# A change to a kernel

A Trainium2 kernel in Tile. Each change is traced through the code before it is run; then its result is given, and at the end why.

## The inputs

From the reference program:

~~~python
D_MODEL = 1024
BATCH = 1
SEQ = 256
DEPTH = 2
RET_HEAD_DIM = 128
RET_WIDTH = D_MODEL // 2
RET_HEADS = RET_WIDTH // RET_HEAD_DIM
HGRN_HEAD_DIM = 128
HGRN_WIDTH = D_MODEL - RET_WIDTH
HGRN_HEADS = HGRN_WIDTH // HGRN_HEAD_DIM
MIX_WIDTH = RET_WIDTH + HGRN_WIDTH
IN_WIDTHS = [RET_WIDTH] * 4 + [HGRN_WIDTH] * 5
IN_COLS = sum(IN_WIDTHS)
RET_CHUNK = 128
HGRN_CHUNK = 64
ROPE_BASE = 10000.0
N_EXPERTS = 16
CAPACITY_FACTOR = 2
EXPERT_FF = 1024
NORM_EPS = 1e-6
GRID_W = 64
CTX_LEN = 256
N_MIXERS = 2
N_POOL_GROUPS = 4
POOL_WINDOWS = (2, 4, 8, 16)
POOL_GROUP_DIM = D_MODEL // N_POOL_GROUPS
HEAD_DIM = 128
N_Q_HEADS = D_MODEL // HEAD_DIM
N_KV_HEADS = 2
Q_PER_KV = N_Q_HEADS // N_KV_HEADS
QKV_DIM = (N_Q_HEADS + 2 * N_KV_HEADS) * HEAD_DIM
ROPE_THETA = 10000.0
Q_BLOCK = 128
D_FF = 4 * D_MODEL
N_MOD = 6
EPS = 1e-6
N_POOL_LAYERS = (DEPTH + 1) // 2
N_ATTN_LAYERS = DEPTH // 2
_drawn_inputs = setup_inputs
def setup_inputs(seed=0):
    out = dict(first_inputs(seed))
    for name, value in second_inputs(seed + 1).items():
        if name != "x":
            out[name + "_2"] = value
    return out
def setup_inputs(seed=0):
    import zlib
    import numpy as np
    out = dict(_drawn_inputs(seed))
    spreads = {}
    factors = {'ret_norm_g': 3.622,
     'hgrn_norm_g': 3.33,
     'lower_bounds': 7.72,
     'norm2_g': 2.814,
     'final_norm_g': 2.946,
     'g_mix_pre_2': 3.313,
     'g_mlp_post_2': 2.847,
     'g_q_2': 8.0,
     'g_k_2': 8.0,
     'g_mix_post_2': 5.041,
     'pool_scale_2': 2.768}
    for name, (base, spread) in spreads.items():
        noise = np.random.default_rng([zlib.crc32(name.encode()), seed]).standard_normal(out[name].shape)
        drawn = base * np.exp(spread * noise) if base else spread * noise
        out[name] = __import__('jax').numpy.asarray(drawn.astype(out[name].dtype))
    for name, factor in factors.items():
        out[name] = (out[name] * factor).astype(out[name].dtype)
    return out
~~~

## The kernel

This version passes the check below. Parts that the changes do not touch are left out, as marked.

~~~python
from contextlib import ExitStack
import numpy as np
import concourse.bass as bass
import concourse.tile as tile
from concourse import mybir
from concourse.masks import make_identity
from concourse._compat import with_exitstack
F32 = mybir.dt.float32
F32R = mybir.dt.float32r
U8 = mybir.dt.uint8
AF = mybir.ActivationFunctionType
ALU = mybir.AluOpType
AX = mybir.AxisListType
P = 128
T = 256
D = 1024
KT = D // P
DEPTH = 2
HEADS = 4
NE = 16
CAP = 32
EPS = 1e-6
# ... lines 23 to 29 stand in the diff
               ("mlp_post", 16), ("pool_scale", 8), ("ret", 8), ("hgrn", 8), ("lower", 8), ("b_ada", 96), ("cond", 16)):
    COLS[_n] = (_at, _at + _w)
    _at += _w
NCOLS = _at
def rr(ap):
    return ap.bitcast(F32R)
@with_exitstack
def tile_two_blocks(ctx: ExitStack, tc: tile.TileContext, ap, out, taps=None, stop=None):
    nc = tc.nc
    PE, ACT, DVE, POOL, SP = nc.tensor, nc.scalar, nc.vector, nc.gpsimd, nc.sync
    cst = ctx.enter_context(tc.tile_pool(name="cst", bufs=1))
    ring = ctx.enter_context(tc.tile_pool(name="ring", bufs=RING))
    wsp = ctx.enter_context(tc.tile_pool(name="wsp", bufs=3))
    wk = ctx.enter_context(tc.tile_pool(name="wk", bufs=1))
    sm = ctx.enter_context(tc.tile_pool(name="sm", bufs=2))
    psb = ctx.enter_context(tc.tile_pool(name="psb", bufs=2, space=bass.MemoryType.PSUM))
    psm = ctx.enter_context(tc.tile_pool(name="psm", bufs=4, space=bass.MemoryType.PSUM))
    counter = [0]
    def nm(s):
        counter[0] += 1
        return f"{s}_{counter[0]}"
    def w8(tag):
        return wk.tile([P, 2048], F32, tag=tag, name=nm(tag))
    def w4(tag):
        return wk.tile([P, 1024], F32, tag=tag, name=nm(tag))
    def small(n, tag, dt=F32, parts=P, bufs=2):
        return sm.tile([parts, n], dt, tag=tag, name=nm(tag), bufs=bufs)
    def big():
        return psb.tile([P, 1024], F32, tag="big", name=nm("big"))
    def med():
        return psm.tile([P, 512], F32, tag="med", name=nm("med"))
    def tap(name, t):
        if taps is not None and name in taps:
            SP.dma_start(taps[name], t)
    def slab(src, n=1024, **split):
        t = ring.tile([P, 1024], F32, tag="slab", name=nm("slab"))
        v = t[:, :n]
        if split:
            v = v.rearrange("p (a b) -> p a b", **split)
        SP.dma_start(v, src)
        return t
    def split(t):
        hi = wsp.tile([P, 1024], F32, tag="wh", name=nm("wh"))
        ACT.copy(rr(hi), t)
        lo = wsp.tile([P, 1024], F32, tag="wl", name=nm("wl"))
        DVE.tensor_tensor(rr(lo), t, hi, op=ALU.subtract)
# ... lines 76 to 78 left out
    def split_k1(w, k):
        return split(slab(w[k * P:(k + 1) * P, :]))
    def mm3(ps, a, b, first, last, fresh=True):
# ... lines 82 to 106 left out
    mod = cst.tile([P, DEPTH, 2, 48], F32, name="mod")
    lbc = cst.tile([P, 2, HEADS], F32, name="lbc")
    def col(name, i, n):
        a = COLS[name][0] + i
        return cols[:, a:a + n]
# ... lines 112 to 117 left out
    def rstd_of(src, n, junk):
        ss = small(1, "ss")
        ACT.activation(junk[:, :n], src, AF.Square, accum_out=ss)
        return rsqrt(ss, 1, n)
    def normalize(src, dst, junk):
        for tt in range(2):
            r = rstd_of(src[:, tt, :], D, junk)
            DVE.tensor_scalar(dst[:, tt, :], src[:, tt, :], r, None, op0=ALU.mult)
    def transposed(src, ks, evac):
        ks = list(ks)
        for i in range(0, len(ks), 2):
            ps = med()
            for j, k in enumerate(ks[i:i + 2]):
                for tt in range(2):
                    PE.transpose(ps[:, j * T + tt * P:j * T + (tt + 1) * P], src(tt, k), ident)
            for j, k in enumerate(ks[i:i + 2]):
                evac(k, ps[:, j * T:(j + 1) * T])
# ... lines 135 to 140 left out
    def xT_pair():
        H = wk.tile([P, KT, T], F32, tag="xh", name=nm("xh"))
        L = wk.tile([P, KT, T], F32, tag="xl", name=nm("xl"))
        return H, L
# ... lines 145 to 151 left out
    def rows(c, tag):
        r = w4(tag)
        for half in range(2):
            ps = med()
            for j in range(4):
                k = half * 4 + j
                PE.matmul(ps[:, j * P:(j + 1) * P], c[:, k:k + 1].to_broadcast([P, P]), ident, start=True, stop=True)
            ACT.copy(r[:, half * 512:(half + 1) * 512], ps)
        return r
    def out_linear(acc, w, H, L):
        for kk in range(KT):
            wh, wl = split_k1(w, kk)
            for tt in range(2):
                a = (H[:, kk, tt * P:(tt + 1) * P], L[:, kk, tt * P:(tt + 1) * P])
                for half in range(2):
                    o = half * 512
                    mm3(acc[tt][:, o:o + 512], a, (wh[:, o:o + 512], wl[:, o:o + 512]), kk == 0, kk == KT - 1)
    def lower_bounds():
        a, b = col("lower", 0, 4), col("lower", 4, 4)
        m = small(4, "lbm")
        DVE.tensor_tensor(m, a, b, op=ALU.max)
        e = small(8, "lbe")
        DVE.tensor_tensor(e[:, 0:4], a, m, op=ALU.subtract)
        DVE.tensor_tensor(e[:, 4:8], b, m, op=ALU.subtract)
        ACT.activation(e, e, AF.Exp)
        s = small(4, "lbs")
        DVE.tensor_tensor(s, e[:, 0:4], e[:, 4:8], op=ALU.add)
        DVE.reciprocal(s, s)
        DVE.tensor_tensor(e[:, 0:4], e[:, 0:4], s, op=ALU.mult)
        DVE.tensor_tensor(e[:, 4:8], e[:, 4:8], s, op=ALU.mult)
# ... lines 182 to 188 stand in the diff
        normalize(h, xn.rearrange("p (a d) -> p a d", a=2), junk)
# ... lines 190 to 199 stand in the diff
                    kk = k2 * 2 + k
                    first, last = kk == 0, kk == KT - 1
                    if token:
                        for tt in range(2):
                            a = (xh[:, kk, tt * P:(tt + 1) * P], xl[:, kk, tt * P:(tt + 1) * P])
                            mm3(out_ps[tt], a, (wh[:, k * 512:(k + 1) * 512], wl[:, k * 512:(k + 1) * 512]), first, last)
                    else:
# ... lines 207 to 212 stand in the diff
        q2, kd = QD[:, :1024], QD[:, 1024:]
        ps = chunk(4, False)
        sg = w4("w5")
        for i in range(2):
            sl = slice(i * 512, (i + 1) * 512)
            ACT.activation(sg[:, sl], ps[:, sl], AF.Sigmoid)
            DVE.scalar_tensor_tensor(q2[:, sl], ps[:, sl], QS, sg[:, sl], op0=ALU.mult, op1=ALU.mult)
        for d in range(2):
# ... lines 221 to 223 left out
            for i in range(2):
                sl = slice(i * 512, (i + 1) * 512)
                ACT.activation(f[:, sl], ps[:, sl], AF.Sigmoid)
                ACT.activation(kf[:, sl], ps[:, sl], AF.Sigmoid, scale=-1.0)
            if l > 0:
                for i in range(HEADS):
                    sl = slice(i * T, (i + 1) * T)
                    DVE.tensor_scalar(f[:, sl], f[:, sl], lbc[:, 1, i:i + 1], lbc[:, 0, i:i + 1], op0=ALU.mult, op1=ALU.add)
                    DVE.tensor_scalar(kf[:, sl], kf[:, sl], lbc[:, 1, i:i + 1], None, op0=ALU.mult)
        DVE.tensor_tensor(kd, KKv[:, 0, :], KKv[:, 1, :], op=ALU.add)
        DVE.tensor_tensor(QQv[:, 1, :], q2, FB2[:, :1024], op=ALU.mult)
        DVE.tensor_tensor(QQv[:, 0, :], q2, FB2[:, 1024:], op=ALU.mult)
        def lvl(t, b, start, n):
            base = t[:, start:start + 1]
            p0 = list(list(base.ap)[0])
            return bass.AP(base.tensor, base.offset, [p0, [2 * b, n // (2 * b)], [1024 + b, 2], [1, b]])
        ST = w8("d2").rearrange("p (s h t) -> p s h t", s=2, h=HEADS)
        def scores(lhs, rhs, mask):
            for tt in range(2):
                ps = med()
                for i in range(HEADS):
                    o = i * T + tt * P
                    PE.matmul(ps[:, i * P:(i + 1) * P], lhs[:, o:o + P], rhs(o), start=True, stop=True)
                dst = ST[:, tt, :, tt * P:(tt + 1) * P]
                src = ps.rearrange("p (h t) -> p h t", h=HEADS)
                if mask is None:
                    ACT.copy(dst, src)
# ... lines 251 to 257 stand in the diff
            return kb
        def double(b, tf, tb, n):
            nb = 1024 // (2 * b)
            QP, QSv = (QQv[:, d, :].rearrange("p (n c i) -> p n c i", c=2, i=b) for d in (1, 0))
            KS, KP = (KKv[:, d, :].rearrange("p (n c i) -> p n c i", c=2, i=b) for d in (0, 1))
            tfv = tf.rearrange("p (n c) -> p n c", c=2)
            tbv = tb.rearrange("p (n c) -> p n c", c=2)
            def upd(x, y):
                DVE.tensor_tensor(x, x, y.to_broadcast([P, nb, b]), op=ALU.mult)
            upd(QP[:, :, 1, :], tfv[:, :, 0:1])
            upd(KS[:, :, 0, :], tfv[:, :, 1:2])
# ... lines 269 to 292 stand in the diff
                    o = i * T + tt * P
                    PE.matmul(ps[:, i * P:(i + 1) * P], kb[:, o:o + P], lvl(QQ, b, o, P), start=True, stop=True)
                dst = ST[:, tt, :, tt * P:(tt + 1) * P]
                src = ps.rearrange("p (h t) -> p h t", h=HEADS)
                if n == 0:
                    ACT.copy(dst, src)
                else:
                    DVE.copy_predicated(dst, masks[:, n, :].unsqueeze(1).to_broadcast([P, HEADS, P]), src)
            state = double(b, state[0], state[1], n)
            if n == 0:
                scores(kd, lambda o: q2[:, o:o + P], 0)
        for a, lhs, rhs in ((0, KKv[:, 0, :], QQv[:, 1, :]), (1, KKv[:, 1, :], QQv[:, 0, :])):
            ps = med()
            for i in range(HEADS):
                o, u = i * T + a * P, i * T + (1 - a) * P
                PE.matmul(ps[:, i * P:(i + 1) * P], lhs[:, o:o + P], rhs[:, u:u + P], start=True, stop=True)
            ACT.copy(ST[:, a, :, (1 - a) * P:(2 - a) * P], ps.rearrange("p (h t) -> p h t", h=HEADS))
        def evac2(ps2, dst, silu):
            for tt in range(2):
                sl = slice(tt * 512, (tt + 1) * 512)
                if silu:
                    s = w4("w5")
                    ACT.activation(s[:, :512], ps2[tt], AF.Sigmoid)
                    DVE.tensor_tensor(dst[:, sl], ps2[tt], s[:, :512], op=ALU.mult)
                else:
                    ACT.copy(dst[:, sl], ps2[tt])
        QK = w8("d5")
        for d in range(2):
            ps2 = chunk(d, True)
            for tt in range(2):
                pv = ps2[tt].rearrange("p (h c i) -> p h c i", h=HEADS, c=2)
                t = w4("w5")
                t1 = t[:, :512].rearrange("p (h c i) -> p h c i", h=HEADS, c=2)
                t2 = t[:, 512:].rearrange("p (h c i) -> p h c i", h=HEADS, c=2)
                for c in range(2):
                    cs, sn = (rot[:, tt, x, :].unsqueeze(1).to_broadcast([P, HEADS, 64]) for x in range(2))
# ... lines 329 to 334 left out
        for d in range(2):
            def put(k, ps, d=d):
                ACT.copy(QT[:, d * 1024 + k * T:d * 1024 + (k + 1) * T], ps)
# ... lines 338 to 350 left out
        rgs, hi, hgs = w4("w2"), w4("w1"), w4("w3")
# ... lines 352 to 355 left out
        for tt in range(2):
# ... lines 357 to 363 left out
            ss = small(4, "ss4")
            DVE.tensor_reduce(ss, sq[:, :512].rearrange("p (h d) -> p h d", h=HEADS), axis=AX.X, op=ALU.add)
            r = rsqrt(ss, 4, P)
            o = RH[:, tt * 512:(tt + 1) * 512]
            DVE.tensor_tensor(o.rearrange("p (h d) -> p h d", h=HEADS), ps.rearrange("p (h d) -> p h d", h=HEADS),
                              r.unsqueeze(2).to_broadcast([P, HEADS, P]), op=ALU.mult)
            DVE.tensor_tensor(o, o, rgs[:, tt * 512:(tt + 1) * 512], op=ALU.mult)
        for tt in range(2):
            ps = med()
            for i in range(HEADS):
                for st in range(2):
                    PE.matmul(ps[:, i * P:(i + 1) * P], ST[:, st, i, tt * P:(tt + 1) * P],
                              hi[:, st * 512 + i * P:st * 512 + (i + 1) * P], start=st == 0, stop=st == 1)
            sq = w4("w5")
            r = rstd_of(ps, 512, sq)
            DVE.scalar_tensor_tensor(RH[:, 1024 + tt * 512:1024 + (tt + 1) * 512], ps, r, hgs[:, tt * 512:(tt + 1) * 512],
                                     op0=ALU.mult, op1=ALU.mult)
        mh, ml = xT_pair()
        def gain(k):
            return col("ret", l * 4 + k, 1) if k < 4 else col("hgrn", l * 4 + k - 4, 1)
        def src(tt, k):
            o = (k // 4) * 1024 + tt * 512 + (k % 4) * P
            return RH[:, o:o + P]
        transposed(src, range(KT), to_hl(mh, ml, gain))
        acc = [big(), big()]
        out_linear(acc, w_out, mh, ml)
        for tt in range(2):
# ... lines 391 to 397 stand in the diff
        xT = wk.tile([P, KT, T], F32, tag="xh", name=nm("xh"))
        def put(k, ps):
            ACT.activation(xT[:, k, :], ps, AF.Copy, scale=col("norm2", l * 8 + k, 1))
        transposed(lambda tt, k: xnv[:, tt, k * P:(k + 1) * P], range(KT), put)
        wr = small(KT * NE, "wr", bufs=1).rearrange("p (k e) -> p k e", k=KT)
        POOL.dma_start(wr, ap["w_router"][l].rearrange("(k p) e -> p k e", p=P))
        aff = small(2 * NE, "aff").rearrange("p (a e) -> p a e", a=2)
        lg = med()
        for tt in range(2):
            for k in range(KT):
                PE.matmul(lg[:, tt * NE:(tt + 1) * NE], xT[:, k, tt * P:(tt + 1) * P], wr[:, k, :], start=k == 0, stop=k == KT - 1)
        lgv = lg[:, :2 * NE].rearrange("p (a e) -> p a e", a=2)
        mx = small(2, "mx")
        DVE.tensor_reduce(mx, lgv, axis=AX.X, op=ALU.max)
        DVE.tensor_tensor(aff, lgv, mx.unsqueeze(2).to_broadcast([P, 2, NE]), op=ALU.subtract)
        ACT.activation(aff, aff, AF.Exp)
        se = small(2, "se")
        DVE.tensor_reduce(se, aff, axis=AX.X, op=ALU.add)
        DVE.reciprocal(se, se)
        DVE.tensor_tensor(aff, aff, se.unsqueeze(2).to_broadcast([P, 2, NE]), op=ALU.mult)
        pa = med()
        for tt in range(2):
            PE.transpose(pa[:NE, tt * P:(tt + 1) * P], aff[:, tt, :], ident)
        rt = w4("w3")
        work, chosen, pos = (rt[:NE, i * T:(i + 1) * T] for i in range(3))
        ACT.copy(work, pa[:NE, :T])
        m8 = small(8, "m8", parts=NE)
        for _ in range(CAP // 8):
            DVE.max(m8, work)
            DVE.match_replace(work, m8, work, -1.0)
        DVE.tensor_scalar(chosen, work, 0.0, None, op0=ALU.is_lt)
        DVE.tensor_tensor_scan(pos, chosen, zrow, 0.0, op0=ALU.add, op1=ALU.add)
        DVE.tensor_tensor(pos, pos, chosen, op=ALU.mult)
        pp = med()
        for tt in range(2):
# ... lines 433 to 436 left out
        for tt in range(2):
            o = one[:, tt * 512:(tt + 1) * 512]
            DVE.tensor_tensor(rr(o).rearrange("p (e s) -> p e s", e=NE), iota.unsqueeze(1).to_broadcast([P, NE, CAP]),
                              posT[:, tt * NE:(tt + 1) * NE].unsqueeze(2).to_broadcast([P, NE, CAP]), op=ALU.is_equal)
        xh8, xl8 = w8("d3"), w8("d5")
        ACT.copy(rr(xh8), xn)
        DVE.tensor_tensor(rr(xl8), xn, xh8, op=ALU.subtract)
        xe = [w8("d0"), w8("d1")]
        for k in range(KT):
            ps = med()
            for tt in range(2):
                for i, x in enumerate((xh8, xl8)):
                    o = tt * D + k * P
                    PE.matmul(ps, rr(x[:, o:o + P]), rr(one[:, tt * 512:(tt + 1) * 512]), start=tt == 0 and i == 0, stop=tt == 1 and i == 1)
            dst = xe[k // 4][:, (k % 4) * 512:(k % 4 + 1) * 512]
            g = col("norm2", l * 8 + k, 1)
            if k % 2:
                ACT.activation(dst, ps, AF.Copy, scale=g)
            else:
                DVE.tensor_scalar(dst, ps, g, None, op0=ALU.mult)
        for tt in range(2):
            DVE.tensor_tensor(gat[:, tt * 512:(tt + 1) * 512].rearrange("p (e s) -> p e s", e=NE),
                              one[:, tt * 512:(tt + 1) * 512].rearrange("p (e s) -> p e s", e=NE),
                              aff[:, tt, :].unsqueeze(2).to_broadcast([P, NE, CAP]), op=ALU.mult)
        pg = w4("w2")
        for i in range(2):
            ps = med()
            for j in range(2):
                g = i * 2 + j
# ... lines 466 to 471 stand in the diff
                for half in range(2):
                    for j in range(4):
                        PE.matmul(dst[32 * j:32 * j + 32, half * 512:(half + 1) * 512], act(k, j), sl[j][:, half * 512:(half + 1) * 512],
                                  start=k == 0, stop=k == KT - 1, skip_group_check=True)
        for g in range(4):
            def xe_l(k8, j):
                o = (k8 % 4) * 512 + (4 * g + j) * CAP
# ... lines 479 to 484 stand in the diff
                sl = slice(half * 512, (half + 1) * 512)
# ... lines 486 to 491 stand in the diff
            hT = w4("w5")
            for i in range(2):
                ps = med()
                for j in range(4):
                    o = (i * 4 + j) * P
                    PE.transpose(ps[:, j * P:(j + 1) * P], hid[:, o:o + P], ident)
                ACT.copy(hT[:, i * 512:(i + 1) * 512], ps)
            Y = big()
            expert_mm(Y, ap["w_down"], lambda f, j: hT[:, f * P + j * 32:f * P + (j + 1) * 32], g)
            ye = w4("t0")
            for half in range(2):
                sl = slice(half * 512, (half + 1) * 512)
                ACT.copy(ye[:, sl], Y[:, sl])
                for tt in range(2):
# ... lines 506 to 513 stand in the diff
        cc = col("cond", 0, 16).rearrange("p (k r) -> p k r", r=2)
        sg = small(16, "scs").rearrange("p (k r) -> p k r", r=2)
        ACT.activation(sg, cc, AF.Sigmoid)
        DVE.tensor_tensor(sc[:, :, 0:2], cc, sg, op=ALU.mult)
        for third in range(3):
            ps = med()
            for k in range(KT):
                s = [slab(ap["w_ada"][l, k * P:(k + 1) * P, third * 2048 + i * 1024:third * 2048 + (i + 1) * 1024]) for i in range(2)]
# ... lines 522 to 527 stand in the diff
                PE.transpose(pt[:, i * P:(i + 1) * P], t[:, i * P:(i + 1) * P], ident)
            pv = pt.rearrange("p (i j c) -> p j i c", i=4, j=4)
# ... lines 530 to 535 stand in the diff
        return g
    def gate_rows(l, r, c, post, tag):
# ... lines 538 to 547 stand in the diff
    def add_normed(x, tt, y, grow, junk):
        r = rstd_of(y, D, junk)
        t = junk
        for half in range(2):
# ... lines 552 to 591 stand in the diff
                ps = med()
                for g2 in range(2):
                    g = half * 2 + g2
                    for k in range(2):
                        kk = 2 * g + k
                        a = (dh[:, kk, tt * P:(tt + 1) * P], dl[:, kk, tt * P:(tt + 1) * P])
                        o = (2 * g2 + k) * 256
                        wh, wl = wp[half]
# ... lines 600 to 607 stand in the diff
            wh, wl = split_k2(ap["w_mlp_in"][l], k2, c)
            for k in range(2):
                kk = k2 * 2 + k
                for f in range(4):
                    o = k * 512 + f * P
                    mm3(ph[f // 2][:, (f % 2) * T:(f % 2 + 1) * T], (wh[:, o:o + P], wl[:, o:o + P]), (H[:, kk, :], L[:, kk, :]), kk == 0, kk == KT - 1, f % 2 == 0)
        hh, hl = w4(tg[0]), w4(tg[1])
        for i in range(2):
            sl = slice(i * 512, (i + 1) * 512)
            r, sq = small(512, "relu", bufs=1), small(512, "relu2", bufs=1)
            ACT.activation(r, ph[i], AF.Relu)
            DVE.tensor_tensor(sq, r, r, op=ALU.mult)
            ACT.copy(rr(hh[:, sl]), sq)
            DVE.tensor_tensor(rr(hl[:, sl]), sq, hh[:, sl], op=ALU.subtract)
        return hh, hl
    def mlp_out_mm(ps, hid, w, tt, half, f, first, last):
        hh, hl = hid
        o, u = f * T + tt * P, half * 512
        mm3(ps, (hh[:, o:o + P], hl[:, o:o + P]), (w[0][:, u:u + 512], w[1][:, u:u + 512]), first, last)
    def mlp_lat(l, H, L, tags):
        acc = [big(), big()]
        def out_part(c, hid):
            for f in range(4):
                w = split_k1(ap["w_mlp_out"][l], c * 4 + f)
                for tt in range(2):
                    for half in range(2):
                        mlp_out_mm(acc[tt][:, half * 512:(half + 1) * 512], hid, w, tt, half, f, c == 0 and f == 0, c == 7 and f == 3)
        prev = None
        for c in range(8):
            hid = mlp_in(l, c, H, L, tags[c % 2])
            if prev is not None:
                out_part(c - 1, prev)
            prev = hid
        out_part(7, prev)
        return acc
    ctx_x = ctx_acc = None
    kvc = cst.tile([P, 4, T], F32, name="kvc")
    def qkv_chunk(H, L, c):
        out_ps = [med(), med()]
# ... lines 647 to 663 left out
    def rope(src, nh, tt, dst, junk):
# ... lines 665 to 667 left out
        t1, t2 = view(junk[:, :n]), view(junk[:, 512:512 + n])
        s, d = view(src), view(dst)
        for c in range(2):
            cs, sn = (axial[:, tt, x, :].rearrange("p (a i) -> p a i", a=2).unsqueeze(1).to_broadcast([P, nh, 2, 32]) for x in range(2))
# ... lines 672 to 675 left out
    def ctx_kv(H, L, tg):
        ps2 = qkv_chunk(H, L, 2)
        kn = w4(tg)
        for tt in range(2):
            head_norm(ps2[tt], 2, 1, kn[:, tt * 256:(tt + 1) * 256], kn[:, 512:])
            ACT.copy(kvc[:, 2 + tt, :], ps2[tt][:, 256:])
        def put(k, ps):
            ACT.copy(kvc[:, k, :], ps)
        transposed(lambda tt, k: kn[:, tt * 256 + k * P:tt * 256 + (k + 1) * P], range(2), put)
    def attention(x):
        l = 1
        H, L = modulated(x, l, 0, 0, "mix_pre", w8("d0"), w4("w5"))
# ... lines 688 to 694 left out
        for c in (2, 0, 1):
# ... lines 696 to 699 left out
            for tt in range(2):
                junk = w4("w5")
# ... lines 702 to 706 left out
            def put(k, ps):
                ACT.copy(kTv[:, k, T:] if c == 2 else qTv[:, c * 4 + k, :], ps)
            transposed(lambda tt, k: qn[:, tt * n + k * P:tt * n + (k + 1) * P], range(nh), put)
        oh, ol = xT_pair()
        for i in range(8):
            kv = i // 4
            pT = w8("d2" if i % 2 else "d3").rearrange("p (k t) -> p k t", k=4, t=512)
            pr = w4("w2" if i % 2 else "w3")
            for tt in range(2):
                ps = med()
                PE.matmul(ps, qTv[:, i, tt * P:(tt + 1) * P], kTv[:, kv, :], start=True, stop=True)
                mx = small(2, "amx", bufs=4)
                DVE.tensor_reduce(mx[:, 0:1], ps, axis=AX.X, op=ALU.max)
                DVE.tensor_scalar(mx[:, 1:2], mx[:, 0:1], -QS, None, op0=ALU.mult)
                se = small(2, "ase", bufs=4)
                pv = pr[:, tt * 512:(tt + 1) * 512]
                ACT.activation(pv, ps, AF.Exp, bias=mx[:, 1:2], scale=QS, accum_out=se[:, 0:1])
                DVE.reciprocal(se[:, 1:2], se[:, 0:1])
                DVE.tensor_scalar(pv, pv, se[:, 1:2], None, op0=ALU.mult)
                pt = med()
                for k in range(4):
                    PE.transpose(pt[:, k * P:(k + 1) * P], pv[:, k * P:(k + 1) * P], ident)
                ACT.copy(pT[:, :, tt * P:(tt + 1) * P], pt.rearrange("p (k t) -> p k t", k=4))
            po = med()
            for k in range(4):
                PE.matmul(po[:, :T], Vv[:, k, kv * P:(kv + 1) * P], pT[:, k, :T], start=k == 0, stop=k == 3)
            ACT.copy(rr(oh[:, i, :]), po[:, :T])
            DVE.tensor_tensor(rr(ol[:, i, :]), po[:, :T], oh[:, i, :], op=ALU.subtract)
        grow = gate_rows(l, 0, 2, "mix_post", "w0")
        acc = [big(), big()]
# ... lines 737 to 804 stand in the diff
    c = {}
    half = 64
    inv = (np.float32(10000.0) ** (-np.arange(half, dtype=f) / f(half))).astype(f)
    ang = np.arange(T, dtype=f)[:, None] * inv[None, :]
    c["rot"] = np.stack([np.cos(ang), np.sin(ang)], 1).reshape(2, P, P).transpose(1, 0, 2).reshape(P, 256)
    inv = np.power(f(10000.0), -np.arange(0, half, 2, dtype=f) / f(half)).astype(f)
    t = np.arange(T)
    ang = np.concatenate([(t // 64).astype(f)[:, None] * inv, (t % 64).astype(f)[:, None] * inv], 1)
    c["axial"] = np.stack([np.cos(ang), np.sin(ang)], 1).reshape(2, P, P).transpose(1, 0, 2).reshape(P, 256)
    lg = np.log1p(-(2.0 ** (-5.0 - np.arange(HEADS))))
    dist = np.abs(np.arange(384)[None, :] - 128 - np.arange(P)[:, None])
    c["decay"] = np.concatenate([np.exp(g * dist) * QS for g in lg], 1)
    s = np.arange(P)
    m = [s[:, None] == s[None, :]]
    for b in (2, 4, 8, 16, 32, 64):
        m.append((s[:, None] // (2 * b) == s[None, :] // (2 * b)) & (s[:, None] // b != s[None, :] // b))
    c["masks"] = np.stack(m, 1).reshape(P, 7 * P)
    c["iota"] = np.broadcast_to(np.arange(1, CAP + 1), (P, CAP))
# ... lines 823 to 830 stand in the diff
        return a.reshape(-1, P).T
    n = {"norm1": "norm1_g", "norm2": "norm2_g", "final": "final_norm_g", "mix_pre": "g_mix_pre_2", "mix_post": "g_mix_post_2",
         "mlp_pre": "g_mlp_pre_2", "mlp_post": "g_mlp_post_2", "pool_scale": "pool_scale_2", "ret": "ret_norm_g",
         "hgrn": "hgrn_norm_g", "lower": "lower_bounds", "b_ada": "b_ada_2"}
    i = {k: np.asarray(v) for k, v in i.items()}
    parts = [columns(i[n[k]]) for k in COLS if k != "cond"]
    cond = np.stack([columns(i["c_2"]), columns(i["c_ctx_2"])], 2).reshape(P, 16)
    a = {"cols": np.concatenate(parts + [cond], 1), "x": i["x"][0], "ctx": i["ctx_2"][0], "w_in": i["w_in"], "w_out": i["w_out"],
         "w_router": i["w_router"], "w_gate": i["w_gate"], "w_up": i["w_up"], "w_down": i["w_down"], "w_ada": i["w_ada_2"],
         "w_pool": i["w_pool_2"][0], "w_qkv": i["w_qkv_2"][0], "g_q": i["g_q_2"], "g_k": i["g_k_2"], "w_o": i["w_o_2"][0],
         "w_mlp_in": i["w_mlp_in_2"], "w_mlp_out": i["w_mlp_out_2"]}
    a.update(constants())
    return {k: np.ascontiguousarray(v) for k, v in a.items()}
def kernel(**inputs):
# ... lines 845 to 851 left out
    out = nc.dram_tensor("out_0_dram", (T, D), F32, kind="ExternalOutput").ap()
# ... lines 853 to 855 left out
    return r.results[0]["out_0_dram"].reshape(1, T, D)
~~~

## The check

Each version is built for the chip and then run in the instruction-level simulator with its race detector on. The run must end, and the outputs must be finite and agree with the reference within bounds. A version can fail by a data race, a semaphore race, a deadlock, NaN or inf, wrong values, a read of memory that it has not written, or a refusal by the build. The simulator fills memory that was never written with NaN and refuses most reads of bytes that still belong to an earlier tile. Tile gives a tile its slot at its first write; tiles of one tag take their slots in the order in which the code first writes them, while other ready work may be reordered; a deadlock over slots is found when the kernel is built.

## Change 1, to the kernel above

~~~diff
--- before.py
+++ after.py
@@ -23,7 +23,7 @@
 QS = 128 ** -0.5
 WINDOWS = (2, 4, 8, 16)
 LEVELS = (1, 2, 4, 8, 16, 32)
-RING = 15
+RING = 14
 COLS = {}
 _at = 0
 for _n, _w in (("norm1", 16), ("norm2", 16), ("final", 8), ("mix_pre", 16), ("mix_post", 16), ("mlp_pre", 16),
@@ -182,7 +182,7 @@
         DVE.tensor_tensor(s, e[:, 0:4], e[:, 4:8], op=ALU.add)
         DVE.tensor_tensor(lbc[:, 0, :], s, e[:, 0:4], op=ALU.subtract)
         DVE.tensor_scalar(lbc[:, 1, :], lbc[:, 0, :], -1.0, 1.0, op0=ALU.mult, op1=ALU.add)
-    def mixer(l):
+    def mixer(l, fill):
         w_in, w_out = ap["w_in"][l], ap["w_out"][l]
         xh, xl = xT_pair()
         xn, junk = w8("d0"), w4("w5")
@@ -190,10 +190,8 @@
         transposed(lambda tt, k: xn[:, tt * D + k * P:tt * D + (k + 1) * P], range(KT),
                    to_hl(xh, xl, lambda k: col("norm1", l * 8 + k, 1)))
         def chunk(c, token):
-            if token:
-                out_ps = [med(), med()]
-            else:
-                out_ps = big()
+            acc = big()
+            out_ps = [acc[:, :512], acc[:, 512:]] if token else acc
             for k2 in range(4):
                 wh, wl = split_k2(w_in, k2, c)
                 for k in range(2):
@@ -207,6 +205,7 @@
                         for i in range(HEADS):
                             o = k * 512 + i * P
                             mm3(out_ps[:, i * T:(i + 1) * T], (wh[:, o:o + P], wl[:, o:o + P]), (xh[:, kk, :], xl[:, kk, :]), first, last, i % 2 == 0)
+            fill()
             return out_ps
         QQ, KK, FB2, QD = w8("d0"), w8("d1"), w8("d3"), w8("d4")
         QQv, KKv = (t.rearrange("p (a x) -> p a x", a=2) for t in (QQ, KK))
@@ -251,7 +250,7 @@
                 else:
                     DVE.copy_predicated(dst, masks[:, mask, :].unsqueeze(1).to_broadcast([P, HEADS, P]), src)
         tf, tb = FB2[:, :1024], FB2[:, 1024:]
-        tot = [w4("t0"), w4("t1")]
+        tot = [w4("t0"), small(512, "tot", bufs=1)]
         def level_products(b):
             kb = w4("w4")
             ACT.copy(kb.rearrange("p (n c i) -> p n c i", c=2, i=b), lvl(KK, b, 0, 1024))
@@ -269,24 +268,14 @@
             upd(QSv[:, :, 0, :], tbv[:, :, 1:2])
             upd(KP[:, :, 1, :], tbv[:, :, 0:1])
             o = tot[n % 2]
-            nf, nb_ = o[:, :nb], o[:, 512:512 + nb]
+            half = 256 if n % 2 else 512
+            nf, nb_ = o[:, :nb], o[:, half:half + nb]
             POOL.tensor_tensor(nf, tfv[:, :, 0], tfv[:, :, 1], op=ALU.mult)
             POOL.tensor_tensor(nb_, tbv[:, :, 0], tbv[:, :, 1], op=ALU.mult)
             return nf, nb_
         state = [tf, tb]
-        first_kb = []
-        def do_level(n, b):
-            kb = level_products(b)
-            mask = None if b == 64 else n + 1
-            scores(kb, lambda o: lvl(QQ, b, o, P), mask)
-        pend = []
         for n, b in enumerate((1, 2, 4, 8, 16, 32, 64)):
             kb = level_products(b)
-            pend.append((n, b, kb))
-            if n == 0:
-                pass
-            lv = pend.pop()
-            ps_l = []
             for tt in range(2):
                 ps = med()
                 for i in range(HEADS):
@@ -391,7 +380,7 @@
             for half in range(2):
                 sl = slice(half * 512, (half + 1) * 512)
                 DVE.tensor_tensor(h[:, tt, sl], h[:, tt, sl], acc[tt][:, sl], op=ALU.add)
-    def moe(l, filler):
+    def moe_route(l):
         xn, junk = w8("d2"), w4("w5")
         xnv = xn.rearrange("p (a d) -> p a d", a=2)
         normalize(h, xnv, junk)
@@ -466,6 +455,8 @@
                 for tt in range(2):
                     PE.transpose(ps[:, j * T + tt * P:j * T + (tt + 1) * P], gat[:, tt * 512 + g * P:tt * 512 + (g + 1) * P], ident)
             ACT.copy(pg[:, i * 512:(i + 1) * 512], ps)
+        return xe, pg
+    def moe_experts(l, xe, pg, filler):
         def expert_mm(dst, w, act, g):
             for k in range(KT):
                 sl = [slab(w[l, 4 * g + j, k * P:(k + 1) * P, :]) for j in range(4)]
@@ -479,6 +470,7 @@
                 return xe[k8 // 4][:, o:o + CAP]
             G, U = big(), big()
             expert_mm(G, ap["w_gate"], xe_l, g)
+            filler(3 * g)
             sg = w4("w3")
             hid = w4("w4")
             for half in range(2):
@@ -486,6 +478,7 @@
                 ACT.activation(sg[:, sl], G[:, sl], AF.Sigmoid)
                 DVE.tensor_tensor(sg[:, sl], G[:, sl], sg[:, sl], op=ALU.mult)
             expert_mm(U, ap["w_up"], xe_l, g)
+            filler(3 * g + 1)
             for half in range(2):
                 sl = slice(half * 512, (half + 1) * 512)
                 DVE.tensor_tensor(hid[:, sl], U[:, sl], sg[:, sl], op=ALU.mult)
@@ -506,8 +499,8 @@
                     ps = med()
                     PE.matmul(ps, pg[:, g * T + tt * P:g * T + (tt + 1) * P], ye[:, sl], start=True, stop=True)
                     DVE.tensor_tensor(h[:, tt, sl], h[:, tt, sl], ps, op=ALU.add)
-            filler(g)
-    def ada(l):
+            filler(3 * g + 2)
+    def ada_steps(l):
         t = w4("t1")
         sc = t[:, 512:768].rearrange("p (k m) -> p k m", k=KT)
         DVE.memset(sc, 0.0)
@@ -522,6 +515,8 @@
                 for j in range(4):
                     PE.matmul(ps[32 * j:32 * j + 32, :], sc[:, k, :], s[j // 2][:, (j % 2) * 512:(j % 2 + 1) * 512],
                               start=k == 0, stop=k == KT - 1, skip_group_check=True)
+                if k < KT - 1:
+                    yield
             ACT.copy(t[:, :512], ps)
             pt = med()
             for i in range(4):
@@ -530,6 +525,7 @@
             b = col("b_ada", l * 48 + third * 16, 16).rearrange("p (j i) -> p j i", j=4)
             for r in range(2):
                 DVE.tensor_tensor(mod[:, l, r, third * 16:(third + 1) * 16].rearrange("p (j i) -> p j i", j=4), pv[:, :, :, r], b, op=ALU.add)
+            yield
     def mod_gain(l, r, c, pre):
         g = small(8, "mg", bufs=4)
         DVE.scalar_tensor_tensor(g, mod[:, l, r, c * 8:(c + 1) * 8], 1.0, col(pre, l * 8, 8), op0=ALU.add, op1=ALU.mult)
@@ -538,10 +534,10 @@
         g = small(8, "gg", bufs=4)
         DVE.tensor_tensor(g, mod[:, l, r, c * 8:(c + 1) * 8], col(post, l * 8, 8), op=ALU.mult)
         return rows(g, tag)
-    def modulated(x, l, r, c, pre, xn, junk):
+    def modulated(x, l, r, c, pre, xn, junk, pair=None):
         xv = xn.rearrange("p (a d) -> p a d", a=2)
         normalize(x, xv, junk)
-        H, L = xT_pair()
+        H, L = pair or xT_pair()
         transposed(lambda tt, k: xv[:, tt, k * P:(k + 1) * P], range(KT),
                    to_mod(H, L, mod_gain(l, r, c + 1, pre), mod[:, l, r, c * 8:(c + 1) * 8]))
         return H, L
@@ -552,40 +548,33 @@
             sl = slice(half * 512, (half + 1) * 512)
             DVE.scalar_tensor_tensor(t[:, sl], y[:, sl], r, grow[:, sl], op0=ALU.mult, op1=ALU.mult)
             POOL.tensor_tensor(x[:, tt, sl], x[:, tt, sl], t[:, sl], op=ALU.add)
-    def pool_mix(x, r, tg):
+    def pool_mix(x, r, grow, srow, tg, final=None):
         l = 0
-        xn, junk = w8(tg[0]), w4(tg[3])
-        xv = xn.rearrange("p (a d) -> p a d", a=2)
-        normalize(x, xv, junk)
-        gain, shift = mod_gain(l, r, 1, "mix_pre"), mod[:, l, r, 0:8]
-        dh, dl = xT_pair()
-        rc = slab(ap["counts"], n=1024)
-        W = T + 16
+        xm = w8(tg[0])
+        xv = xm.rearrange("p (a d) -> p a d", a=2)
+        band = [slab(ap["band"][i]) for i in range(2)]
+        for tt in range(2):
+            if final is not None:
+                q = rstd_of(x[:, tt, :], D, w4(tg[2 + tt]))
+                DVE.scalar_tensor_tensor(x[:, tt, :], x[:, tt, :], q, final, op0=ALU.mult, op1=ALU.mult)
+            q = rstd_of(x[:, tt, :], D, w4(tg[2 + tt]))
+            DVE.scalar_tensor_tensor(xv[:, tt, :], x[:, tt, :], q, grow, op0=ALU.mult, op1=ALU.mult)
+            for half in range(2):
+                sl = slice(half * 512, (half + 1) * 512)
+                POOL.tensor_tensor(xv[:, tt, sl], xv[:, tt, sl], srow[:, sl], op=ALU.add)
+        dh, dl = xT_pair() if r == 0 else (w8(t).rearrange("p (k t) -> p k t", k=KT) for t in tg[4:6])
         for g in range(4):
-            w = WINDOWS[g]
-            buf = w8(tg[1])
-            pad, s2 = (buf[:, i * 2 * W:(i + 1) * 2 * W].rearrange("p (k t) -> p k t", k=2) for i in range(2))
-            POOL.memset(pad, 0.0)
-            def put(k, ps):
-                DVE.tensor_scalar(pad[:, k % 2, 8:8 + T], ps, gain[:, k:k + 1], shift[:, k:k + 1], op0=ALU.mult, op1=ALU.add)
-            transposed(lambda tt, k: xv[:, tt, k * P:(k + 1) * P], (2 * g, 2 * g + 1), put)
-            DVE.tensor_tensor(s2[:, :, 0:W - 1], pad[:, :, 0:W - 1], pad[:, :, 1:W], op=ALU.add)
-            cur, n, step = s2, W - 1, 2
-            tmp = w8(tg[2])
-            alt = [tmp[:, i * 2 * W:(i + 1) * 2 * W].rearrange("p (k t) -> p k t", k=2) for i in range(2)]
-            while step < w:
-                nxt = alt[(step // 2) % 2]
-                DVE.tensor_tensor(nxt[:, :, 0:n - step], cur[:, :, 0:n - step], cur[:, :, step:n], op=ALU.add)
-                cur, n, step = nxt, n - step, step * 2
-            o = 8 - w // 2
-            d = tmp[:, 4 * W:4 * W + 2 * T].rearrange("p (k t) -> p k t", k=2)
-            DVE.tensor_tensor(d, cur[:, :, o:o + T], rc[:, g * T:(g + 1) * T].unsqueeze(1).to_broadcast([P, 2, T]), op=ALU.mult)
-            DVE.tensor_tensor(d, d, pad[:, :, 8:8 + T], op=ALU.subtract)
-            ACT.copy(rr(dh[:, 2 * g:2 * g + 2, :]), d)
-            DVE.tensor_tensor(rr(dl[:, 2 * g:2 * g + 2, :]), d, dh[:, 2 * g:2 * g + 2, :], op=ALU.subtract)
+            ps = med()
+            for j in range(2):
+                k = 2 * g + j
+                for tt in range(2):
+                    PE.matmul(ps[:, j * T:(j + 1) * T], xv[:, tt, k * P:(k + 1) * P], band[tt][:, g * T:(g + 1) * T], start=tt == 0, stop=tt == 1)
+            pv = ps.rearrange("p (k t) -> p k t", k=2)
+            ACT.copy(rr(dh[:, 2 * g:2 * g + 2, :]), pv)
+            DVE.tensor_tensor(rr(dl[:, 2 * g:2 * g + 2, :]), pv, dh[:, 2 * g:2 * g + 2, :], op=ALU.subtract)
         wp = [split(slab(ap["w_pool"][2 * i:2 * i + 2].rearrange("g (k p) e -> p (g k) e", p=P), a=4)) for i in range(2)]
-        scale = rows(col("pool_scale", 0, 8), tg[3])
-        grow = gate_rows(l, r, 2, "mix_post", tg[4])
+        scale = rows(col("pool_scale", 0, 8), tg[1][0])
+        gate = gate_rows(l, r, 2, "mix_post", tg[1][1])
         y = w8(tg[0])
         for tt in range(2):
             for half in range(2):
@@ -600,8 +589,7 @@
                         mm3(ps[:, g2 * 256:(g2 + 1) * 256], a, (wh[:, o:o + 256], wl[:, o:o + 256]), k == 0, k == 1)
                 o = tt * D + half * 512
                 DVE.tensor_tensor(y[:, o:o + 512], ps, scale[:, half * 512:(half + 1) * 512], op=ALU.mult)
-            junk = w4(tg[5])
-            add_normed(x, tt, y[:, tt * D:(tt + 1) * D], grow, junk)
+            add_normed(x, tt, y[:, tt * D:(tt + 1) * D], gate, w4(tg[2 + tt]))
     def mlp_in(l, c, H, L, tg):
         ph = [med(), med()]
         for k2 in range(4):
@@ -737,68 +725,92 @@
         out_linear(acc, ap["w_o"], oh, ol)
         for tt in range(2):
             add_normed(x, tt, acc[tt], grow, w4("w5"))
+    def stepper(gens):
+        def take(n):
+            for _ in range(n):
+                if not gens:
+                    return
+                try:
+                    next(gens[0])
+                except StopIteration:
+                    gens.pop(0)
+        return take
+    cs = {}
+    def ctx_mlp_in(c):
+        cs["hid"] = mlp_in(0, c, cs["H"], cs["L"], ("w0", "w1"))
+    def ctx_mlp_out(c):
+        for fp in range(2):
+            w = [split_k1(ap["w_mlp_out"][0], c * 4 + fp * 2 + f) for f in range(2)]
+            for tt in range(2):
+                for half in range(2):
+                    ps = med()
+                    for f in range(2):
+                        mlp_out_mm(ps, cs["hid"], w[f], tt, half, fp * 2 + f, f == 0, f == 1)
+                    a = cs["acc"][:, tt, half * 512:(half + 1) * 512]
+                    if c == 0 and fp == 0:
+                        ACT.copy(a, ps)
+                    else:
+                        DVE.tensor_tensor(a, a, ps, op=ALU.add)
+    def view8(t):
+        return t.rearrange("p (k t) -> p k t", k=KT)
+    def ctx_fill(n):
+        if n == 0:
+            cs["x"] = w8("d2").rearrange("p (a d) -> p a d", a=2)
+            SP.dma_start(cs["x"], ap["ctx"].rearrange("(a p) d -> p a d", p=P))
+            g = rows(mod_gain(0, 1, 1, "mix_pre"), "w0")
+            s = rows(mod[:, 0, 1, 0:8], "w1")
+            pool_mix(cs["x"], 1, g, s, ("d3", ("w0", "w1"), "t1", "t1", "d4", "d5"))
+            tap("ca", cs["x"])
+            cs["H"], cs["L"] = modulated(cs["x"], 0, 1, 3, "mlp_pre", w8("d3"), w4("t1"), (view8(w8("d4")), view8(w8("d5"))))
+            cs["acc"] = w8("d3").rearrange("p (a d) -> p a d", a=2)
+        elif n >= 2:
+            c, part = divmod(n - 2, 2)
+            (ctx_mlp_out if part else ctx_mlp_in)(c)
     lower_bounds()
-    mixer(0)
+    gens0, gens1 = [ada_steps(0)], [ada_steps(1)]
+    take0, take1 = stepper(gens0), stepper(gens1)
+    mixer(0, lambda: take0(2))
     tap("mix0", h)
     if stop == "mix0":
         return
-    ada(0)
-    ada(1)
-    cs = {}
-    def filler0(g):
-        if g == 0:
-            cs["x"] = w8("d4").rearrange("p (a d) -> p a d", a=2)
-            SP.dma_start(cs["x"], ap["ctx"].rearrange("(a p) d -> p a d", p=P))
-            pool_mix(cs["x"], 1, ("d2", "d3", "d5", "w0", "w1", "t1"))
-            tap("ca", cs["x"])
-            cs["H"], cs["L"] = modulated(cs["x"], 0, 1, 3, "mlp_pre", w8("d2"), w4("w0"))
-            cs["acc"] = w8("d5").rearrange("p (a d) -> p a d", a=2)
-        for c in (2 * g, 2 * g + 1):
-            hid = mlp_in(0, c, cs["H"], cs["L"], ("w0", "w1"))
-            for fp in range(2):
-                w = [split_k1(ap["w_mlp_out"][0], c * 4 + fp * 2 + f) for f in range(2)]
-                for tt in range(2):
-                    for half in range(2):
-                        ps = med()
-                        for f in range(2):
-                            mlp_out_mm(ps, hid, w[f], tt, half, fp * 2 + f, f == 0, f == 1)
-                        a = cs["acc"][:, tt, half * 512:(half + 1) * 512]
-                        if c == 0 and fp == 0:
-                            ACT.copy(a, ps)
-                        else:
-                            DVE.tensor_tensor(a, a, ps, op=ALU.add)
-        if g == 3:
-            grow = gate_rows(0, 1, 5, "mlp_post", "w0")
-            for tt in range(2):
-                add_normed(cs["x"], tt, cs["acc"][:, tt, :], grow, w4("t1"))
-            tap("cb", cs["x"])
-            H, L = modulated(cs["x"], 1, 1, 0, "mix_pre", w8("d2"), w4("w0"))
-            ctx_kv(H, L, "w1")
-    moe(0, filler0)
+    r = moe_route(0)
+    take0(30)
+    moe_experts(0, *r, lambda n: None)
     tap("moe0", h)
-    if stop == "moe0":
-        return
-    mixer(1)
+    mixer(1, lambda: take1(2))
     tap("mix1", h)
-    moe(1, lambda g: None)
+    r = moe_route(1)
+    take1(30)
+    moe_experts(1, *r, ctx_fill)
     tap("moe1", h)
-    grow = rows(col("final", 0, 8), "w0")
+    final = rows(col("final", 0, 8), "w2")
+    g = rows(mod_gain(0, 0, 1, "mix_pre"), "w3")
+    s = rows(mod[:, 0, 0, 0:8], "w4")
+    pool_mix(h, 0, g, s, ("d0", ("w3", "w4"), "w5", "t0"), final)
+    tap("xa0", h)
+    for c in (5, 6, 7):
+        ctx_mlp_in(c)
+        ctx_mlp_out(c)
+    H, L = modulated(h, 0, 0, 3, "mlp_pre", w8("d0"), w4("w5"))
+    gate = gate_rows(0, 0, 5, "mlp_post", "t0")
+    acc = mlp_lat(0, H, L, (("w0", "w1"), ("w2", "w3")))
+    cgate = gate_rows(0, 1, 5, "mlp_post", "w4")
     for tt in range(2):
-        r = rstd_of(h[:, tt, :], D, w4("w5"))
-        DVE.scalar_tensor_tensor(h[:, tt, :], h[:, tt, :], r, grow, op0=ALU.mult, op1=ALU.mult)
-    tap("fin", h)
-    pool_mix(h, 0, ("d0", "d1", "d2", "w0", "w1", "w5"))
-    tap("xa0", h)
-    for l in range(2):
-        if l == 1:
-            attention(h)
-            tap("xa1", h)
-        H, L = modulated(h, l, 0, 3, "mlp_pre", w8("d0"), w4("w5"))
-        grow = gate_rows(l, 0, 5, "mlp_post", "w4")
-        acc = mlp_lat(l, H, L, (("w0", "w1"), ("w2", "w3")))
-        for tt in range(2):
-            add_normed(h, tt, acc[tt], grow, w4("w5"))
-        tap(f"xb{l}", h)
+        add_normed(cs["x"], tt, cs["acc"][:, tt, :], cgate, w4("t1"))
+    tap("cb", cs["x"])
+    H, L = modulated(cs["x"], 1, 1, 0, "mix_pre", w8("d3"), w4("t1"), (view8(w8("d4")), view8(w8("d5"))))
+    ctx_kv(H, L, "w4")
+    for tt in range(2):
+        add_normed(h, tt, acc[tt], gate, w4("w5"))
+    tap("xb0", h)
+    attention(h)
+    tap("xa1", h)
+    H, L = modulated(h, 1, 0, 3, "mlp_pre", w8("d0"), w4("w5"))
+    gate = gate_rows(1, 0, 5, "mlp_post", "w4")
+    acc = mlp_lat(1, H, L, (("w0", "w1"), ("w2", "w3")))
+    for tt in range(2):
+        add_normed(h, tt, acc[tt], gate, w4("w5"))
+    tap("xb1", h)
     SP.dma_start(out.rearrange("(a p) d -> p a d", p=P), h)
 def constants():
     f = np.float32
@@ -823,8 +835,9 @@
     r = []
     for w in WINDOWS:
         lo, hi = np.clip(t - w // 2, 0, T), np.clip(t + w - w // 2, 0, T)
-        r.append(1.0 / (hi - lo))
-    c["counts"] = np.broadcast_to(np.concatenate(r), (P, 1024))
+        inside = (t[:, None] >= lo[None, :]) & (t[:, None] < hi[None, :])
+        r.append(np.where(inside, 1.0 / (hi - lo)[None, :], 0.0) - np.eye(T))
+    c["band"] = np.concatenate(r, 1).reshape(2, P, 1024)
     return {k: np.ascontiguousarray(v.astype(f)) for k, v in c.items()}
 def arrays_of(i):
     def columns(a):
~~~

### Trace

1. Hunks in order.
 - `RING` 15→14: one 4 KiB slab slot fewer.
 - `mixer(l, fill)`: the token chunk takes one `big()` (two banks) instead of two `med()`, and `fill()` runs after each chunk.
 - `tot[1]`: a `small(512)` tile replaces tag `t1`, with a half offset of 256. Dead level code goes.
 - `moe` splits into `moe_route` and `moe_experts`, with fillers at 3g, 3g+1, 3g+2.
 - `ada` becomes the generator `ada_steps`, holding `t1` and a `med` bank across yields.
 - `modulated` gains `pair`.
 - `pool_mix` uses a band matmul, row-form gain and shift, and optional `final`.
 - The driver is reordered and the context MLP is spread over the second MoE.
 - The `counts` constant becomes `band`.

2. Ring and space. Does any place keep more than 14 slabs live? `expert_mm` uses 4 per k and `pool_mix` keeps 2 bands plus 2 weights. An `ada` step consumes its 2 slabs before its `yield`, so none stays live across one. In bytes per partition, the ring loses 4096 and `tot` adds 512·4 = 2048. No other printed tag grows, so space shrinks.

3. Token chunk. `out_ps = [acc[:, :512], acc[:, 512:]]`: each half is 2048 bytes, exactly one bank, so `start` in one half cannot clear the bits of the other. The Trainium skill's PSUM page makes the zero region one 2 KiB bank by the written quadrants. `evac2` and the rotary code only index `ps2[tt]` and rearrange it, which a slice allows. `fill()` takes no `big`, and two `big` slots serve one chunk at a time. PSUM is 2·2 + 4·1 = 8 banks.

4. `tot`. n=0: nb=512, into `t0` at 0:512 and 512:1024. n=1: nb=256, half=256, into `tot` at 0:256 and 256:512, which just fits. n=3: nb=64, at 0:64 and 256:320. n=6: nb=8, in `t0`. Reads alternate with writes between the two tiles, so no level overwrites its own source.

5. Generator count. Each third has 8 k-steps, with 7 yields inside and 1 after evacuation: 24 in all. Nine input widths give nine chunks, and `take0(2)` gives 18. Then `take0(30)` makes 6 more steps, meets `StopIteration`, pops, and returns on `if not gens`. Even with fewer fills the 30 complete it. The first reader of `mod` is now in `ctx_fill(0)` or later, after both `take0(30)` and `take1(30)`.

6. Can `ada` deadlock on slots? Its `ps` is open over up to eight steps, so it spans about four chunks and, for the last third (steps 16 and 17 done), all of `moe_route`. That leaves three `med` slots. The printed mixer and routing code keeps one or two `med` tiles live at once: `lg` ends at `aff` before `pa` starts, and `scores` holds one. Its `t` in `t1` lives the same span. The printed mixer no longer names `t1`, and printed `moe_route` uses xh, d0 to d3, d5, w2, w3, w5 in pool `wk`. Lines 338–350 and 433–436 are left out, so the tags of `one` and `gat` and of the retention temporaries are not visible; no printed line conflicts. The open accumulation owns its bank, so other groups' start flags do not reach it.

7. Band arithmetic. Each window gives a 256×256 array indexed [source, output]. The concatenation is 256×1024, reshaped to (2, 128, 1024), and `slab(ap["band"][i])` takes [128, 1024]. The matmul contracts tokens: lhsT `xv[:, tt, k*P:...]` is token × channel and rhs is token × output, so the product is channel × output, as `dh` needs. Old window: `o = 8 - w//2` with w terms, t−w/2 to t+w/2−1; new lo and hi match. The old padding was zero after gain and shift, and the band simply omits outside tokens. `- np.eye(T)` replaces the subtraction of `pad`. For j=1, `start` clears the bits of the bank after j=0 has finished, and its data stay.

8. Gain and shift as rows. `rows` multiplies a broadcast column by `ident`, giving c[n] on every partition, so x·q·gain + shift equals the old form. The operands of `POOL.tensor_tensor(xv..., srow...)` are all SBUF. `pv` is the only PSUM input of the DVE subtract. `dh` and `dl` are written through `rr`, as before.

9. `final` path: x·q·final in place, then a second `rstd_of` on the new x, the earlier order of final norm and pool norm. `tg[2+tt]` is `w5`, `t0` for r=0 and `t1`, `t1` for r=1. `tg[4:6]` gives `d4`, `d5`, and the generator unpacks to two.

10. Context tags inside `moe_experts(1)`. Live there: `xe` in d0/d1, `pg` in w2, and w3, w4, w5, t0. The filler takes d2 to d5, w0, w1, t1. Old d2, d3, d5 contents (`xn`, `xh8`, `xl8`) are last read while `xe` is built. In d3 the order is `xm`, `y`, `modulated`'s xn, then `acc`, each after the last use of the previous. d4/d5 hold `dh`/`dl`, then H/L through `pair`. w0/w1 hold rows, then scale and gate, then `hid`. The filler needs only `med`, while `G` waits in `big`.

11. Fill indices. n=0 sets up and n=1 does nothing. n=2 gives c=0 in, 3 out; n=6 gives c=2 in; n=10 gives c=4 in, 11 out. The driver does 5, 6, 7. `acc` is first written by `ACT.copy` at c=0, fp=0, so no uninitialized sum.

12. Tail. `gate` in t0 stays live through `mlp_lat`, whose tags are w0 to w3; the context part uses w4, t1, d3 to d5, so t0 is free of rivals. The latent `acc` keeps both `big` slots while context code uses `med`. d3 `acc` is read by `add_normed` before `w8("d3")` is written again. `kvc` is filled before `attention(h)`. `r`, `g` and `s` at outer level shadow no closure that reads them in the printed lines.

13. Weighing. No printed line yields a fault. The riskiest new access is `ada_steps` holding `t1` and a `med` bank across mixer and routing. The move `tot = [w4("t0"), small(512, "tot", bufs=1)]` closes the printed conflict, and `take1(30)` ends the hold before the filler needs `t1`. The remaining exposure is a slot deadlock from unseen tags. The forecast is a pass.

Verdict before the run: it passes the check (chance of passing: 85 in 100).

### Result

The version passed the check.

## Why change 1 passed

A near version deadlocked:

~~~text
DeadlockException: Deadlock detected!
Tile wr_1077_5244 (needed by I-5245, InstDMACopy from kernel.py::391) is waiting for a slot of tag 'wr' of pool 'sm' (bufs=1); all of that tag's slots are held by wr_303_1738.
Tile t1_80_612 (needed by I-663, InstTensorTensor from kernel.py::272) is waiting for a slot of tag 't1' of pool 'wk' (bufs=1); all of that tag's slots are held by t1_36_298.
[cut]
~~~

From that version to this one:

~~~diff
--- before.py
+++ after.py
@@ -24,5 +24,5 @@
 WINDOWS = (2, 4, 8, 16)
 LEVELS = (1, 2, 4, 8, 16, 32)
-RING = 15
+RING = 14
 COLS = {}
 _at = 0
@@ -251,5 +251,5 @@
                     DVE.copy_predicated(dst, masks[:, mask, :].unsqueeze(1).to_broadcast([P, HEADS, P]), src)
         tf, tb = FB2[:, :1024], FB2[:, 1024:]
-        tot = [w4("t0"), w4("t1")]
+        tot = [w4("t0"), small(512, "tot", bufs=1)]
         def level_products(b):
             kb = w4("w4")
@@ -269,5 +269,6 @@
             upd(KP[:, :, 1, :], tbv[:, :, 0:1])
             o = tot[n % 2]
-            nf, nb_ = o[:, :nb], o[:, 512:512 + nb]
+            half = 256 if n % 2 else 512
+            nf, nb_ = o[:, :nb], o[:, half:half + nb]
             POOL.tensor_tensor(nf, tfv[:, :, 0], tfv[:, :, 1], op=ALU.mult)
             POOL.tensor_tensor(nb_, tbv[:, :, 0], tbv[:, :, 1], op=ALU.mult)
~~~

The easiest place to break is tag `t1` in pool `wk`, which has `bufs=1`. `ada_steps` takes `t = w4("t1")` and clears `sc` in it at the first `fill()`, after the mixer's first chunk. It holds `t` until its last third is evacuated, in `take0(30)` or `take1(30)`, after `moe_route`.

In the near version `tot = [w4("t0"), w4("t1")]` asked for the same slot inside that span. The message shows `t1_80_612`, needed by I-663, an `InstTensorTensor`, waiting on `t1_36_298`. Line 272 of the near version is `POOL.tensor_tensor(nf, ...)` in `double`, which first writes `tot[1]` at n=1; the only earlier printed request for `t1` is `ada_steps`' tile. The remaining steps that would free the slot come later in program order. They take new `med` tiles, and in that tag's order the scores of the later levels, which need that product through `state`, come first. The `wr_1077_5244` wait on `wr_303_1738` is likely downstream of it.

The rule comes from the message and code: a one-slot tag cannot serve a new tile while its holder's last use lies behind that tile's work.

`small(512, "tot", bufs=1)` removes the request. `half = 256 if n % 2 else 512` makes the smaller tile enough: at n=1, `nb` is 256, so the halves are 0:256 and 256:512.

The kernel before the change also had `w4("t1")` in `tot`. There `ada(0)` and `ada(1)` ran whole after `mixer(0)`, so no `ada` tile was held inside a mixer.

On a chip. No chip run of this version is shown, and a pass in the simulator leaves that open.

The trace in hindsight. The forecast was right. Step 6 decided it: `ada_steps` holds `t1` across the mixer and "The printed mixer no longer names `t1`"; step 13 names the `tot` line as what closes it. Step 4's ranges recount correctly (512, 256, 64 and 8), as do step 5's 24 yields, 18 taken and 6 left. One sentence of step 6 is wrong: `t` does not live "the same span" as `ps`. `ps` is a new tile for each third, while `t` is taken once and held over all 24 steps, which is why `t1` is blocked for the whole mixer.

Step 6 rested on left-out lines 338–350 and 433–436 for the tags of `one`, `gat` and the retention temporaries. The pass settles, since slot deadlocks are found at the build, that no slot cycle arises from them, nor from the `med` bank held across chunks.

To carry over. When work is turned into a generator whose steps are interleaved with another routine, list the tags it holds across each `yield`, and check that the routine between first writes no tile of a `bufs=1` tag on that list.
